# Fusing Vector engine steps in the Newton reciprocal square root and in both layer norms

A Trainium2 kernel in raw Bass, reviewed for correctness before it was run.

## The reference

~~~python
import math
import jax, jax.numpy as jnp
from jax import lax
import numpy as np
D_MODEL = 1024
BATCH = 1
SEQ = 256
DEPTH = 2
MOBA_HEADS = 8
MOBA_HEAD_DIM = 64
MOBA_WIDTH = MOBA_HEADS * MOBA_HEAD_DIM
MOBA_BLOCK = 256
MOBA_TOPK = 3
ROPE_THETA = 10000.0
RET_HEADS = 4
RET_QK_DIM = 128
RET_V_DIM = 256
RET_QK_WIDTH = RET_HEADS * RET_QK_DIM
RET_V_WIDTH = RET_HEADS * RET_V_DIM
RET_CHUNK = 256
PEER_N_KEYS = 128
PEER_N_EXPERTS = PEER_N_KEYS * PEER_N_KEYS
PEER_HEADS = 8
PEER_KEY_DIM = 256
PEER_TOPK = 16
PEER_TOKEN_CHUNK = 128
DN_ALPHA = (2.0 * DEPTH) ** 0.25
DN_BETA = (8.0 * DEPTH) ** -0.25
LN_EPS = 1e-5
NEG = -1e30
IN_SIZES = (MOBA_WIDTH, MOBA_WIDTH, MOBA_WIDTH, RET_QK_WIDTH, RET_QK_WIDTH, RET_V_WIDTH, RET_V_WIDTH, D_MODEL, D_MODEL)
IN_WIDTH = sum(IN_SIZES)
SPLIT_POINTS = tuple(int(v) for v in np.cumsum(IN_SIZES)[:-1])
kernel_name = 'hybrid_moba_retnet_peer_deepnorm'
def layer_norm(x, g, b):
    xf = x.astype(jnp.float32)
    mu = xf.mean(-1, keepdims=True)
    var = jnp.square(xf - mu).mean(-1, keepdims=True)
    return ((xf - mu) * lax.rsqrt(var + LN_EPS) * g.astype(jnp.float32) + b.astype(jnp.float32)).astype(x.dtype)
def group_norm(y):
    yf = y.astype(jnp.float32)
    mu = yf.mean(-1, keepdims=True)
    var = jnp.square(yf - mu).mean(-1, keepdims=True)
    return ((yf - mu) * lax.rsqrt(var + LN_EPS)).astype(y.dtype)
def rope_half(x, pos):
    d = x.shape[-1]
    inv = ROPE_THETA ** (-jnp.arange(0, d, 2, dtype=jnp.float32) / d)
    ang = pos[:, None] * inv[None, :]
    cos, sin = jnp.cos(ang), jnp.sin(ang)
    x1, x2 = x[..., : d // 2], x[..., d // 2:]
    return jnp.concatenate([x1 * cos - x2 * sin, x2 * cos + x1 * sin], axis=-1).astype(x.dtype)
def rotate_retnet(x, pos):
    d = x.shape[-1]
    inv = 1.0 / (ROPE_THETA ** jnp.linspace(0.0, 1.0, d // 2, dtype=jnp.float32))
    ang = pos[:, None] * inv[None, :]
    cos, sin = jnp.cos(ang), jnp.sin(ang)
    x1, x2 = x[..., 0::2], x[..., 1::2]
    return jnp.stack([x1 * cos - x2 * sin, x2 * cos + x1 * sin], axis=-1).reshape(x.shape).astype(x.dtype)
def moba_attention(q, k, v):
    B, H, S, d = q.shape
    nb = S // MOBA_BLOCK
    scale = d ** -0.5
    kb = k.reshape(B, H, nb, MOBA_BLOCK, d)
    vb = v.reshape(B, H, nb, MOBA_BLOCK, d)
    qb = jnp.moveaxis(q.reshape(B, H, nb, MOBA_BLOCK, d), 2, 0)
    k_mean = kb.astype(jnp.float32).mean(axis=3)
    n_sel = min(MOBA_TOPK, nb)
    causal = jnp.tril(jnp.ones((MOBA_BLOCK, MOBA_BLOCK), dtype=bool))
    b_ix = jnp.arange(B)[:, None, None, None]
    h_ix = jnp.arange(H)[None, :, None, None]
    blk_ids = jnp.arange(nb)
    slot_ids = jnp.arange(n_sel)
    def one_block(args):
        i, q_i = args
        gate = jnp.einsum('bhld,bhnd->bhln', q_i.astype(jnp.float32), k_mean)
        gate = jnp.where(blk_ids < i, gate, NEG)
        _, top_idx = lax.top_k(gate, n_sel)
        valid = slot_ids < i
        k_sel = kb[b_ix, h_ix, top_idx]
        v_sel = vb[b_ix, h_ix, top_idx]
        s_sel = jnp.einsum('bhld,bhlrkd->bhlrk', q_i, k_sel).astype(jnp.float32) * scale
        s_sel = jnp.where(valid[:, None], s_sel, NEG).reshape(B, H, MOBA_BLOCK, n_sel * MOBA_BLOCK)
        k_own = lax.dynamic_index_in_dim(kb, i, axis=2, keepdims=False)
        v_own = lax.dynamic_index_in_dim(vb, i, axis=2, keepdims=False)
        s_own = jnp.einsum('bhld,bhkd->bhlk', q_i, k_own).astype(jnp.float32) * scale
        s_own = jnp.where(causal, s_own, NEG)
        p = jax.nn.softmax(jnp.concatenate([s_sel, s_own], axis=-1), axis=-1).astype(v.dtype)
        p_sel = p[..., : n_sel * MOBA_BLOCK].reshape(B, H, MOBA_BLOCK, n_sel, MOBA_BLOCK)
        p_own = p[..., n_sel * MOBA_BLOCK:]
        return (jnp.einsum('bhlrk,bhlrkd->bhld', p_sel, v_sel)
                + jnp.einsum('bhlk,bhkd->bhld', p_own, v_own))
    out = lax.map(one_block, (blk_ids, qb))
    return jnp.moveaxis(out, 0, 2).reshape(B, H, S, d)
def retention(q, k, v):
    B, H, S, dk = q.shape
    dv = v.shape[-1]
    C = RET_CHUNK
    nc = S // C
    log_g = jnp.log(1.0 - 2.0 ** (-5.0 - jnp.arange(H, dtype=jnp.float32)))
    k = k * (dk ** -0.5)
    qc = q.reshape(B, H, nc, C, dk)
    kc = k.reshape(B, H, nc, C, dk)
    vc = v.reshape(B, H, nc, C, dv)
    pos = jnp.arange(C, dtype=jnp.float32)
    diff = pos[:, None] - pos[None, :]
    decay = jnp.where(diff >= 0, jnp.exp(log_g[:, None, None] * jnp.maximum(diff, 0.0)), 0.0)
    scores = jnp.einsum('bhncd,bhnmd->bhncm', qc, kc) * decay[None, :, None]
    y_inner = jnp.einsum('bhncm,bhnme->bhnce', scores, vc)
    k_decay = jnp.exp(log_g[:, None] * (C - 1.0 - pos))
    q_decay = jnp.exp(log_g[:, None] * (pos + 1.0))
    chunk_decay = jnp.exp(log_g * C)
    kv = jnp.einsum('bhncd,bhnce->nbhde', kc * k_decay[None, :, None, :, None], vc)
    def step(state, kv_n):
        return state * chunk_decay[None, :, None, None] + kv_n, state
    _, prev = lax.scan(step, jnp.zeros((B, H, dk, dv), kv.dtype), kv)
    y_cross = jnp.einsum('bhncd,nbhde->bhnce', qc, prev) * q_decay[None, :, None, :, None]
    return (y_inner + y_cross).reshape(B, H, S, dv)
def token_mixer(x, w_in, w_moba_out, w_ret_out, w_out):
    B, S, _ = x.shape
    pad = (-S) % MOBA_BLOCK
    Sp = S + pad
    proj = jnp.einsum('bsd,de->bse', x, w_in)
    q_a, k_a, v_a, q_r, k_r, v_r, g_r, gate_a, gate_r = jnp.split(proj, SPLIT_POINTS, axis=-1)
    def to_heads(t, n_heads):
        t = jnp.pad(t, ((0, 0), (0, pad), (0, 0)))
        return t.reshape(B, Sp, n_heads, -1).transpose(0, 2, 1, 3)
    pos = jnp.arange(Sp, dtype=jnp.float32)
    qa = rope_half(to_heads(q_a, MOBA_HEADS), pos)
    ka = rope_half(to_heads(k_a, MOBA_HEADS), pos)
    va = to_heads(v_a, MOBA_HEADS)
    y_a = moba_attention(qa, ka, va)[:, :, :S]
    y_a = y_a.transpose(0, 2, 1, 3).reshape(B, S, MOBA_WIDTH)
    qr = rotate_retnet(to_heads(q_r, RET_HEADS), pos)
    kr = rotate_retnet(to_heads(k_r, RET_HEADS), pos)
    vr = to_heads(v_r, RET_HEADS)
    y_r = group_norm(retention(qr, kr, vr)[:, :, :S])
    y_r = y_r.transpose(0, 2, 1, 3).reshape(B, S, RET_V_WIDTH)
    y_r = jax.nn.silu(g_r) * y_r
    branch_a = jnp.einsum('bse,ed->bsd', y_a, w_moba_out)
    branch_r = jnp.einsum('bse,ed->bsd', y_r, w_ret_out)
    merged = jax.nn.sigmoid(gate_a) * branch_a + jax.nn.sigmoid(gate_r) * branch_r
    return jnp.einsum('bsd,de->bse', merged, w_out)
def peer_ffn(x, w_query, sub_keys, expert_u, expert_v):
    B, S, D = x.shape
    L = PEER_TOKEN_CHUNK
    xt = x.reshape((B * S) // L, L, D)
    def one_chunk(xc):
        q = jnp.einsum('ld,de->le', xc, w_query).reshape(L, PEER_HEADS, 2, PEER_KEY_DIM // 2)
        s = jnp.einsum('lhpd,pkd->lhpk', q, sub_keys).astype(jnp.float32)
        s_top, i_top = lax.top_k(s, PEER_TOPK)
        cand_s = (s_top[:, :, 0, :, None] + s_top[:, :, 1, None, :]).reshape(L, PEER_HEADS, PEER_TOPK * PEER_TOPK)
        cand_i = (i_top[:, :, 0, :, None] * PEER_N_KEYS + i_top[:, :, 1, None, :]).reshape(L, PEER_HEADS, PEER_TOPK * PEER_TOPK)
        fin_s, fin_pos = lax.top_k(cand_s, PEER_TOPK)
        fin_i = jnp.take_along_axis(cand_i, fin_pos, axis=-1)
        g = jax.nn.softmax(fin_s, axis=-1).astype(xc.dtype)
        u = expert_u[fin_i]
        h = jax.nn.gelu(jnp.einsum('ld,lhkd->lhk', xc, u))
        v = expert_v[fin_i]
        return jnp.einsum('lhk,lhkd->ld', g * h, v)
    return lax.map(one_chunk, xt).reshape(B, S, D)
def setup_inputs(seed: int = 0) -> dict:
    key = jax.random.key(seed)
    ks = jax.random.split(key, 14)
    f32 = jnp.float32
    offsets = np.concatenate([[0], np.cumsum(IN_SIZES)])
    col_scale = np.ones((IN_WIDTH,), np.float32)
    col_scale[offsets[2]:offsets[3]] = DN_BETA
    col_scale[offsets[5]:offsets[6]] = DN_BETA
    x = jax.random.normal(ks[0], (BATCH, SEQ, D_MODEL), f32)
    w_in = jax.random.normal(ks[1], (DEPTH, D_MODEL, IN_WIDTH), f32) * (D_MODEL ** -0.5) * jnp.asarray(col_scale)
    w_moba_out = jax.random.normal(ks[2], (DEPTH, MOBA_WIDTH, D_MODEL), f32) * (MOBA_WIDTH ** -0.5) * DN_BETA
    w_ret_out = jax.random.normal(ks[3], (DEPTH, RET_V_WIDTH, D_MODEL), f32) * (RET_V_WIDTH ** -0.5) * DN_BETA
    w_out = jax.random.normal(ks[4], (DEPTH, D_MODEL, D_MODEL), f32) * (D_MODEL ** -0.5) * DN_BETA
    ln1_g = 1.0 + 0.02 * jax.random.normal(ks[5], (DEPTH, D_MODEL), f32)
    ln1_b = 0.02 * jax.random.normal(ks[6], (DEPTH, D_MODEL), f32)
    peer_w_query = jax.random.normal(ks[7], (DEPTH, D_MODEL, PEER_HEADS * PEER_KEY_DIM), f32) * (D_MODEL ** -0.5)
    peer_sub_keys = jax.random.normal(ks[8], (DEPTH, 2, PEER_N_KEYS, PEER_KEY_DIM // 2), f32) * ((PEER_KEY_DIM // 2) ** -0.5)
    peer_u = jax.random.normal(ks[9], (DEPTH, PEER_N_EXPERTS, D_MODEL), f32) * (D_MODEL ** -0.5)
    peer_v = jax.random.normal(ks[10], (DEPTH, PEER_N_EXPERTS, D_MODEL), f32) * DN_BETA
    ln2_g = 1.0 + 0.02 * jax.random.normal(ks[11], (DEPTH, D_MODEL), f32)
    ln2_b = 0.02 * jax.random.normal(ks[12], (DEPTH, D_MODEL), f32)
    return {'x': x, 'w_in': w_in, 'w_moba_out': w_moba_out, 'w_ret_out': w_ret_out, 'w_out': w_out,
            'ln1_g': ln1_g, 'ln1_b': ln1_b, 'peer_w_query': peer_w_query, 'peer_sub_keys': peer_sub_keys,
            'peer_u': peer_u, 'peer_v': peer_v, 'ln2_g': ln2_g, 'ln2_b': ln2_b}
def reference(x, w_in, w_moba_out, w_ret_out, w_out, ln1_g, ln1_b, peer_w_query, peer_sub_keys,
              peer_u, peer_v, ln2_g, ln2_b):
    for l in range(DEPTH):
        mix = token_mixer(x, w_in[l], w_moba_out[l], w_ret_out[l], w_out[l])
        x = layer_norm(DN_ALPHA * x + mix, ln1_g[l], ln1_b[l])
        ffn = peer_ffn(x, peer_w_query[l], peer_sub_keys[l], peer_u[l], peer_v[l])
        x = layer_norm(DN_ALPHA * x + ffn, ln2_g[l], ln2_b[l])
    return x
_drawn_inputs = setup_inputs
def setup_inputs(seed=0):
    import zlib
    import numpy as np
    out = dict(_drawn_inputs(seed))
    spreads = {}
    factors = {}
    for name, (base, spread) in spreads.items():
        noise = np.random.default_rng([zlib.crc32(name.encode()), seed]).standard_normal(out[name].shape)
        drawn = base * np.exp(spread * noise) if base else spread * noise
        out[name] = __import__('jax').numpy.asarray(drawn.astype(out[name].dtype))
    for name, factor in factors.items():
        out[name] = (out[name] * factor).astype(out[name].dtype)
    return out
~~~

## The kernel before

This version passed the check below.

Parts that the change does not touch are left out, as marked.

~~~python
from contextlib import ExitStack
import concourse.bass as bass
from concourse import mybir
F32 = mybir.dt.float32
R32 = mybir.dt.float32r
I32 = mybir.dt.int32
U32 = mybir.dt.uint32
ALU = mybir.AluOpType
ACT = mybir.ActivationFunctionType
AX_X = mybir.AxisListType.X
P = 128
D = 1024
KD = D // P
SEQ = 256
NT = SEQ // P
DEPTH = 2
IN_WIDTH = 6656
BLK = 512
MH, MD = 8, 64
RH, RK, RV = 4, 128, 256
PH, PK, NKEY, NSEL = 8, 128, 128, 16
NEXP = NKEY * NKEY
ALPHA = (2.0 * DEPTH) ** 0.25
EPS = 1e-5
SCALE = MD ** -0.5
GELU_C = 0.7978845608028654
GELU_A = 0.044715
LOWEST = -3.0e38
HEADS = NT * PH
UNITS = ([("in", n) for n in range(IN_WIDTH // BLK)]
         + [("moba", 0), ("ret", 0), ("ret", 1)]
         + [("query", n) for n in range(4)])
N_IN = IN_WIDTH // BLK
W_RING = 2
UNIT = KD * BLK
SPLIT = [k for k, (kind, _) in enumerate(UNITS) if kind in ("in", "ret")]
QUARTERS = 4
GRANULE = UNIT // QUARTERS
G_RING = 3
N_GRAN = len(SPLIT) * QUARTERS
FIRST_GATE = 9
N_WHOLE = len(UNITS) - len(SPLIT)
assert len(UNITS) % W_RING == 0
W_TURN = 16 * len(UNITS) // W_RING
U_RING = 8
DIAGS = 4
QUERY_STEPS = ([(hp, (0,)) for hp in range(4)] + [(hp, (1,)) for hp in range(4)]
               + [(hp, (0, 1)) for hp in range(4, 2 * PH)])
FIRST_EXP = 7
IDX_BUFS = 3
assert (HEADS - 1) % IDX_BUFS == 0
D_FILLS = ([(b, t) for b in ("q_a", "k_a", "q_r") for t in range(NT)]
# ... lines 53 to 60 left out
A_FILLS = ([("xT", t, g) for t in range(NT) for g in range(2)]
# ... lines 62 to 70 left out
IN_BLOCKS = (("d", "q_a"), ("d", "k_a"), ("a", "v_a"), ("d", "q_r"), ("d", "k_r"), ("a", "v_r0"), ("a", "v_r1"),
             ("d", "g_r0"), ("d", "g_r1"))
def granule_end(n):
# ... lines 74 to 82 left out
    kind, name = IN_BLOCKS[r]
    return kind, (D_FILLS if kind == "d" else A_FILLS).index((name, NT - 1)) + 1
N_G_USED = 3 * FIRST_GATE + 2 * (len(SPLIT) - FIRST_GATE)
ND, NA = len(D_FILLS), len(A_FILLS)
assert ND % 4 == 0 and NA % 4 == 0
CONSTS = {}
# ... lines 89 to 93 left out
N_CONST = _at
def build(nc, x, w_in, w_moba_out, w_ret_out, w_out, ln1_g, ln1_b, peer_w_query, peer_sub_keys,
          peer_u, peer_v, ln2_g, ln2_b, consts, out):
    ctx = ExitStack()
    with ctx:
        def sb(name, cols, dt=F32):
            return ctx.enter_context(nc.sbuf_tensor(name, [P, cols], dt))
        def sem(name):
            return ctx.enter_context(nc.semaphore(name))
# ... lines 103 to 159 left out
        sc1 = sc1.rearrange("p (h n) -> p h n", h=RH)
        lnp = lnp_sb[:, :].rearrange("p (i n) -> p i n", i=2)
        qT_ring, key_T, diags, cur, cur2, cand, cand2, onehot = cut(
            y_sb, (2 * SEQ, 2 * NKEY, DIAGS * P, 2 * NKEY, 2 * NKEY, NSEL * NSEL, NSEL * NSEL, 2 * NSEL * NSEL))
# ... lines 164 to 170 left out
        v_rows = arena[:, U_RING * D:].rearrange("p (r n) -> p r n", r=U_RING)
        (negmax, rsum, rinv, stats, mv, nv, ny, nt, lbase, top, tidxf, fs, posf, picked, gexp, gsum, ginv, gh, hd,
         hx, hth, wts) = cut(small, (16, 16, 16, 48, 16, 8, 8, 8, 1, 32, 32, 16, 32, 32, 16, 1, 1, 16, 16, 16, 16, 16))
        stats = stats.rearrange("p (n c) -> p n c", c=6)
        mv = mv.rearrange("p (n c) -> p n c", c=2)
        top = top.rearrange("p (q k) -> p q k", q=2)
        tidxf = tidxf.rearrange("p (q k) -> p q k", q=2)
# ... lines 178 to 183 left out
        banks = ctx.enter_context(nc.psum_tensor("banks", [P, 8, BLK], F32))
        acc = banks[:, 4:6, :]
        x_ps = banks[:, 6:8, :].rearrange("p a n -> p (a n)")
        def d_bank(*name):
# ... lines 188 to 205 left out
        exp_ready = sem("exp_ready")
        ln1_done = sem("ln1_done")
        ln2_done = sem("ln2_done")
        q_full, q_used = sem("q_full"), sem("q_used")
        s_full, s_used = sem("s_full"), sem("s_used")
# ... lines 211 to 222 left out
        v_used = sem("v_used")
        acc_free = sem("acc_free")
        out_done = sem("out_done")
        u_flat = peer_u.rearrange("l e d -> (l e) d")
# ... lines 227 to 233 left out
        def granule(n):
            (r, q), slot = divmod(n, QUARTERS), n % G_RING
            w = unit(*UNITS[SPLIT[r]])
            if r < FIRST_GATE:
                part, inner = w[:, 2 * q:2 * q + 2, :], BLK
            else:
                part, inner = w[:, :, q * P:(q + 1) * P], P
            hi, lo = (g[:, slot * GRANULE:(slot + 1) * GRANULE].rearrange("p (k n) -> p k n", n=inner)
# ... lines 242 to 245 left out
        def head_of(t, g, c):
            return g + 2 * c if t == 0 else 4 * (g // 2) + g % 2 + 2 * c
        block = ctx.enter_context(nc.Block())
        @block.sync
        def _(sp):
            sp.dma_start(xs, x[0].rearrange("(t p) n -> p t n", p=P)).then_inc(const_in, 16)
            sp.dma_start(ident, consts[:, 0:P]).then_inc(const_in, 16)
            with sp.Fori(0, DEPTH) as l:
                sp.wait_ge(v_used, l * HEADS * NSEL + 1)
                for k, (kind, n) in enumerate(UNITS):
                    w = {"in": w_in, "moba": w_moba_out, "ret": w_ret_out, "query": peer_w_query}[kind]
                    cols = slice(0, D) if kind == "moba" else slice(n * BLK, (n + 1) * BLK)
                    src = w[l, :, cols].rearrange("(k p) n -> p k n", p=P)
                    before = k - W_RING
                    if before in SPLIT:
                        sp.wait_ge(lo_done, l * N_GRAN + QUARTERS * (SPLIT.index(before) + 1))
                    else:
                        whole = before + 1 - (sum(split <= before for split in SPLIT) if before >= 0 else 0)
                        sp.wait_ge(w_used, l * N_WHOLE + N_WHOLE + whole)
                    sp.dma_start(unit(kind, n), src).then_inc(w_in_sem[k % W_RING], 16)
# ... lines 266 to 273 left out
            for t in range(NT):
                sp.wait_ge(ln2_done, NT * (DEPTH - 1) + t + 2)
                sp.dma_start(out[0, t * P:(t + 1) * P, :], xs[:, t, :]).then_inc(out_done, 16)
            sp.wait_ge(out_done, 16 * NT)
        @block.gpsimd
        def _(pool):
            def u_gather(i, b, j):
                pool.wait_ge(u_used, i * NSEL + j + 1)
                pool.sem_inc(order, 1)
                pool.indirect_dma_start(u_rows[:, j % U_RING, :], None, u_flat,
                                        bass.IndirectOffsetOnAxis(ap=idx[b][:, j:j + 1], axis=0)
                                        ).then_inc(u_in[j % U_RING], 16)
            def v_gather(i, b, j):
                pool.wait_ge(v_used, i * NSEL + j + 1)
                pool.sem_inc(order, 1)
                pool.indirect_dma_start(v_rows[:, j % U_RING, :], None, v_flat,
                                        bass.IndirectOffsetOnAxis(ap=idx[b][:, j:j + 1], axis=0)
                                        ).then_inc(v_in[j % U_RING], 16)
# ... lines 292 to 297 left out
            with pool.Fori(0, DEPTH) as l:
                for n in range(N_GRAN):
                    w, hi, lo = granule(n)
                    pool.wait_ge(hi_done, l * N_GRAN + n + 1)
                    pool.sem_inc(order, 1)
                    pool.tensor_tensor(lo, w, hi.bitcast(F32), ALU.subtract).then_inc(lo_done, 1)
                take(l * HEADS, 0)
                for j in range(NSEL):
                    u_gather(l * HEADS, 0, j)
                with pool.Fori(1, HEADS, IDX_BUFS) as h:
                    for step in range(IDX_BUFS):
                        b = (1 + step) % IDX_BUFS
                        i = l * HEADS + h + step
                        take(i, b)
                        for j in range(NSEL):
# ... lines 313 to 317 left out
        def _(pe):
# ... lines 319 to 321 left out
            with pe.Fori(0, DEPTH) as l:
# ... lines 323 to 336 left out
                def transposes(tiles, bank):
                    for c, tile in enumerate(tiles):
                        last = pe.transpose(bank[:, c * P:(c + 1) * P], tile, ident)
                    return last
                pe.wait_ge(ln2_done, l * NT + 1)
                for t in range(NT):
                    for g in range(2):
# ... lines 344 to 351 left out
                def block_(kind, n, name):
                    start, full = (d_start, d_full) if kind == "d" else (a_start, a_full)
                    bank = [start(name, t) for t in range(NT)]
                    for q in range(QUARTERS):
# ... lines 356 to 450 left out
                for b in range(4):
                    for c in range(QUARTERS):
# ... lines 453 to 458 left out
                        for k in range(KD):
                            last = split_product(o, (hi[:, k, :], lo[:, k, :]), (xh[:, k, :], xl[:, k, :]),
                                                 k == 0, k == KD - 1)
                        last.then_inc(a_full if c % 2 else g_used, 1)
                d_ready("yr", 1, 1)
                for t in range(NT):
# ... lines 465 to 482 left out
                for hf in range(2):
                    for c in range(QUARTERS):
# ... lines 485 to 490 left out
                        for k in range(KD):
                            last = split_product(o, (hi[:, k, :], lo[:, k, :]), (xh[:, k, :], xl[:, k, :]),
                                                 k == 0, k == KD - 1)
                        last.then_inc(d_full if c % 2 else g_used, 1)
                d_ready("br", 1, 1, 1)
                for t in range(NT):
# ... lines 497 to 503 left out
                def x1_transposes(t):
                    pe.wait_ge(ln1_done, l * NT + t + 1)
                    for g in range(2):
                        bank = a_start("x1T", t, g)
# ... lines 508 to 547 left out
                for c in range(NT):
                    pe.wait_ge(acc_free, l * NT + c + 1)
                    for hf in range(2):
                        pe.matmul(acc[:, hf, :], alpha_i, xs[:, c, hf * BLK:(hf + 1) * BLK], start=True, stop=False)
                    def sum_head(i, closes=False):
                        for j in range(NSEL):
                            pe.wait_ge(diag_done, i * NSEL + j + 2)
                            pe.wait_ge(v_in[j % U_RING], i * (16 * NSEL // U_RING) + 16 * (j // U_RING + 1))
                            for hf in range(2):
                                last = pe.matmul(acc[:, hf, :], diags[:, j % DIAGS, :],
                                                 v_rows[:, j % U_RING, hf * BLK:(hf + 1) * BLK],
                                                 start=False, stop=closes and j == NSEL - 1)
# ... lines 560 to 564 left out
        def _(act):
# ... lines 566 to 573 left out
            with act.Fori(0, DEPTH) as l:
# ... lines 575 to 581 left out
                def norm_parameters(*prms):
                    for n, prm in enumerate(prms):
                        act.dma_start(lnp[:, n, :], prm[l].partition_broadcast(P)).then_inc(lnp_in, 16)
                def hi_parts(first, end):
                    for n in range(first, end):
# ... lines 587 to 595 left out
                hi_parts(0, 1)
                act.wait_ge(ln2_done, l * NT + 1)
                norm_parameters(ln1_g, ln1_b)
                def split_transposed(name, whole):
                    for t in range(NT):
                        for g in range(2):
                            at = (slice(None), slice(4 * g, 4 * g + 4), slice(t * P, (t + 1) * P))
                            bank = four(a_wait(name, t, g))
                            act.activation(xh[at], bank, ACT.Copy)
# ... lines 605 to 653 left out
                    for g in range(2):
                        copy(dst[:, 4 * g:4 * g + 4, t * P:(t + 1) * P], four(a_wait(name, t, g)), a_used)
                split_transposed("yrT", yrT)
                hi_parts(QUARTERS * N_IN, N_GRAN)
                nq, ns = 2 + len(QUERY_STEPS), len(QUERY_STEPS)
                transposed("x1T", xT, 0)
                for q in range(2):
                    act.wait_ge(q_full, l * nq + q + 1)
                    copy(key_T[:, q, :], banks[:, q, 0:NKEY], q_used)
                by_head = scores.rearrange("p (c h k) -> p c h k", c=NT, k=NKEY)
                def query_out(n):
                    chunks = QUERY_STEPS[n][1]
                    tok = slice(chunks[0] * P, (chunks[-1] + 1) * P)
                    act.wait_ge(q_full, l * nq + 2 + n + 1)
                    if n >= 2:
                        act.wait_ge(s_full, l * ns + n - 1)
                    copy(qT_ring[:, n % 2, tok], banks[:, n % 2, tok], q_used)
                def scores_out(n):
                    hp, chunks = QUERY_STEPS[n]
                    cs = slice(chunks[0], chunks[-1] + 1)
                    act.wait_ge(s_full, l * ns + n + 1)
                    copy(by_head[:, cs, hp, :],
                         banks[:, 2 + n % 2, 0:NT * NKEY].rearrange("p (c k) -> p c k", c=NT)[:, cs, :], s_used)
                def final_exp(i):
                    act.wait_ge(sel_done, i + 1)
                    act.activation(gexp, fs, ACT.Exp, bias=negmax[:, 0:1], accum_out=gsum).then_inc(fexp_done, 1)
                def tanh_of(i):
                    act.wait_ge(pre_done, i + 1)
                    act.activation(hth, hx, ACT.Tanh, scale=GELU_C).then_inc(tanh_done, 1)
                def diagonals(i):
                    for j in range(NSEL):
                        act.wait_ge(v_used, i * NSEL + j + 1 + U_RING - DIAGS)
                        act.activation(diags[:, j % DIAGS, :], ident, ACT.Copy,
                                       scale=wts[:, j:j + 1]).then_inc(diag_done, 1)
                for n in range(ns):
                    if n == 4:
                        transposed("x1T", xT, 1)
                        norm_parameters(ln2_g, ln2_b)
                    query_out(n)
                    if n >= 1:
                        scores_out(n - 1)
                    if n == FIRST_EXP:
                        final_exp(l * HEADS)
                scores_out(ns - 1)
                act.drain().then_inc(s_used, 2)
                with act.Fori(0, HEADS - 1) as h:
                    i = l * HEADS + h
                    tanh_of(i)
                    act.wait_ge(wts_done, i + 1)
                    final_exp(i + 1)
                    diagonals(i)
                last = l * HEADS + HEADS - 1
                tanh_of(last)
                act.wait_ge(wts_done, last + 1)
                diagonals(last)
        @block.vector
        def _(dve):
            def settle():
                dve.drain()
            def rsqrt(n, eps, gain):
                v, y, t = nv[:, 0:n], ny[:, 0:n], nt[:, 0:n]
                settle()
                dve.tensor_scalar(v, mv[:, 0:n, 1], eps, None, ALU.add)
                settle()
                dve.tensor_scalar(t.bitcast(I32), v.bitcast(I32), 1, None, ALU.logical_shift_right)
                settle()
                dve.tensor_scalar(y.bitcast(I32), t.bitcast(I32), -1.0, float(0x5F3759DF), ALU.mult, ALU.add)
                settle()
                for step in range(3):
                    dve.tensor_tensor(t, y, y, ALU.mult)
                    settle()
                    dve.tensor_tensor(t, t, v, ALU.mult)
                    settle()
                    g = gain if step == 2 else 1.0
                    dve.tensor_scalar(t, t, -0.5 * g, 1.5 * g, ALU.mult, ALU.add)
                    settle()
                    dve.tensor_tensor(y, y, t, ALU.mult)
                    settle()
            dve.memset(lbase, 0.0)
            dve.sem_inc(d_used, 4)
            dve.sem_inc(ln2_done, 1)
            dve.sem_inc(u_used, U_RING)
            dve.sem_inc(acc_free, 1)
            dve.sem_inc(idx_taken, 1)
            dve.wait_ge(const_in, 32)
            with dve.Fori(0, DEPTH) as l:
                def d_wait(*name):
                    dve.wait_ge(d_full, l * ND + D_FILLS.index(name) + 1)
                    return d_bank(*name)
                def rope(src, t, heads, view, cos, sin):
                    bank = d_wait(src, t)
                    o = rot[:, rot_slot(src, t), :]
                    n = BLK // heads
                    cosb = cos[:, t, :].unsqueeze(1).to_broadcast([P, heads, n])
                    dve.tensor_tensor(o.rearrange("p (h c) -> p h c", h=heads),
                                      bank.rearrange("p (h c) -> p h c", h=heads), cosb, ALU.mult)
                    s = sin[:, t, :].unsqueeze(1).to_broadcast([P, heads, n])
                    for half in range(2):
                        dve.tensor_tensor(view(t512[:, :].rearrange("p (h c) -> p h c", h=heads), half),
                                          view(bank.rearrange("p (h c) -> p h c", h=heads), 1 - half),
                                          view(s, half), ALU.mult)
                    settle()
                    dve.tensor_tensor(o, o, t512[:, :], ALU.add).then_inc(d_used, 1)
                    settle()
                def halves(a, half):
                    n = a.shape[-1] // 2
                    return a[:, :, half * n:(half + 1) * n]
                def pairs(a, half):
                    return a[:, :, half::2]
                def lo_parts(name, whole):
                    for t in range(NT):
                        for g in range(2):
                            at = (slice(None), slice(4 * g, 4 * g + 4), slice(t * P, (t + 1) * P))
                            dve.wait_ge(a_used, l * NA + A_FILLS.index((name, t, g)) + 5)
                            dve.tensor_tensor(xl[at], whole[at], xh[at].bitcast(F32),
                                              ALU.subtract).then_inc(xl_done, 1)
                lo_parts("xT", xT)
                dve.wait_ge(tables_in, 16)
                for t in range(NT):
                    rope("q_a", t, MH, halves, cos_a, sin_a)
                for t in range(NT):
                    rope("k_a", t, MH, halves, cos_a, sin_a)
                dve.wait_ge(a_full, l * NA + A_FILLS.index(("qaT", 1)) + 1)
                for t in range(NT):
                    rope("q_r", t, RH, pairs, cos_r, sin_r)
                for t, p, per in ((0, p0, 4), (1, p1, 2)):
                    keys = (t + 1) * P
                    m = mask[:, (1 - t) * P:2 * P].unsqueeze(1).to_broadcast([P, per, keys])
                    for g in range(MH // per):
                        bank = d_wait(f"s{t}", g)
                        first = head_of(t, g, 0)
                        dve.scalar_tensor_tensor(p[:, first:first + 2 * per - 1:2, :],
                                                 bank.rearrange("p (h k) -> p h k", h=per), SCALE, m,
                                                 ALU.mult, ALU.add).then_inc(d_used, 1)
                    settle()
                    dve.tensor_reduce(negmax[:, t * MH:(t + 1) * MH], p, AX_X, ALU.max,
                                      negate=True).then_inc(max_ready, 1)
                dve.wait_ge(a_full, l * NA + A_FILLS.index(("kaT", 1)) + 1)
                for t in range(NT):
                    rope("k_r", t, RH, pairs, cos_r, sin_r)
                for g in range(2):
                    bank = d_wait("sc0", g)
                    dve.tensor_tensor(sc0[:, 2 * g:2 * g + 2, :], bank.rearrange("p (h n) -> p h n", h=2),
                                      decay[:, 2 * g:2 * g + 2, :], ALU.mult).then_inc(d_used, 1)
                for g in range(2):
                    bank = d_wait("sc1", g)
                    dve.tensor_tensor(sc1[:, 2 * g:2 * g + 2, :],
                                      bank[:, 0:2 * P].rearrange("p (h n) -> p h n", h=2),
                                      decay[:, 2 * g:2 * g + 2, 0:P], ALU.mult).then_inc(d_used, 1)
                for hf in range(2):
                    for t in range(NT):
                        o = gr[:, t, hf * BLK:(hf + 1) * BLK]
                        dve.wait_ge(th_ready, l * 2 * NT + hf * NT + t + 1)
                        dve.scalar_tensor_tensor(o, o, 1.0, d_wait(f"g_r{hf}", t), ALU.add,
                                                 ALU.mult).then_inc(d_used, 1)
                dve.reciprocal(rinv, rsum)
                settle()
                for t in range(NT):
                    bank = d_wait("ya", t)
                    r = rinv[:, t * MH:(t + 1) * MH].unsqueeze(2).to_broadcast([P, MH, MD])
                    dve.tensor_tensor(ya[:, t, :].rearrange("p (h c) -> p h c", h=MH),
                                      bank.rearrange("p (h c) -> p h c", h=MH), r, ALU.mult).then_inc(d_used, 1)
                for t in range(NT):
                    for h in range(RH):
                        bank = d_wait("yr", t, h // 2)
                        dve.bn_stats(stats[:, t * RH + h, :], bank[:, (h % 2) * RV:(h % 2 + 1) * RV])
                settle()
                for n in range(NT * RH):
                    dve.bn_aggr(mv[:, n, :], stats[:, n, :])
                rsqrt(NT * RH, EPS, 0.5)
                for t in range(NT):
                    for h in range(RH):
                        n = t * RH + h
                        bank = d_bank("yr", t, h // 2)
                        o = gr[:, t, h * RV:(h + 1) * RV]
                        tmp = t512[:, (h % 2) * RV:(h % 2 + 1) * RV]
                        read = dve.tensor_scalar(tmp, bank[:, (h % 2) * RV:(h % 2 + 1) * RV], mv[:, n, 0:1],
                                                 ny[:, n:n + 1], ALU.subtract, ALU.mult)
                        settle()
                        done = dve.tensor_tensor(o, o, tmp, ALU.mult)
                        if h % 2:
                            done.then_inc(d_used, 1)
                            settle()
                lo_parts("yrT", yrT)
                dve.wait_ge(a_used, l * NA + A_FILLS.index(("gate", 3, 1)) + 5)
                dve.wait_ge(a_full, l * NA + A_FILLS.index(("krT", 1)) + 1)
                for which in range(2):
                    for hf in range(2):
                        for g in range(2):
                            c = 4 * hf + 2 * g
                            o = mergedT[:, c:c + 2, :]
                            b = d_wait("br", which, hf, g).rearrange("p (c s) -> p c s", c=2)
                            gate = gT[:, KD * which + c:KD * which + c + 2, :]
                            if which == 0:
                                dve.scalar_tensor_tensor(o, gate, 1.0, b, ALU.add, ALU.mult).then_inc(d_used, 1)
                            else:
                                o2 = t512[:, :].rearrange("p (c s) -> p c s", c=2)
                                dve.scalar_tensor_tensor(o2, gate, 1.0, b, ALU.add, ALU.mult)
                                settle()
                                dve.tensor_tensor(o, o, o2, ALU.add).then_inc(d_used, 1)
                                settle()
                dve.wait_ge(lnp_in, 64 * l + 32)
                for t in range(NT):
                    for hf in range(2):
                        o = xs[:, t, hf * BLK:(hf + 1) * BLK]
                        dve.scalar_tensor_tensor(o, o, 2.0 * ALPHA, d_wait("mix", hf, t), ALU.mult,
                                                 ALU.add).then_inc(d_used, 1)
                        settle()
                        dve.bn_stats(stats[:, hf, :], o)
                    settle()
                    dve.bn_aggr(mv[:, 0, :], stats[:, 0:2, :])
                    rsqrt(1, 4.0 * EPS, 1.0)
                    o = xs[:, t, :]
                    dve.tensor_scalar(o, o, mv[:, 0, 0:1], ny[:, 0:1], ALU.subtract, ALU.mult)
                    settle()
                    dve.tensor_tensor(o, o, lnp[:, 0, :], ALU.mult)
                    settle()
                    dve.tensor_tensor(o, o, lnp[:, 1, :], ALU.add).then_inc(ln1_done, 1)
                settle()
                def select(i, h, fresh=None):
                    if fresh is not None:
                        dve.wait_ge(s_used, l * (len(QUERY_STEPS) + 2) + fresh)
                    dve.tensor_copy(cur.rearrange("p q k -> p (q k)"), scores[:, bass.ds(h * 2 * NKEY, 2 * NKEY)])
                    settle()
                    for q in range(2):
                        dve.max(top[:, q, 0:8], cur[:, q, :])
                    settle()
                    for q in range(2):
                        dve.max_index(tidx[:, q, 0:8], top[:, q, 0:8], cur[:, q, :])
                        dve.match_replace(cur2[:, q, :], top[:, q, 0:8], cur[:, q, :], LOWEST)
                    settle()
                    for q in range(2):
                        dve.max(top[:, q, 8:16], cur2[:, q, :])
                    settle()
                    for q in range(2):
                        dve.max_index(tidx[:, q, 8:16], top[:, q, 8:16], cur2[:, q, :])
                    pair = [P, NSEL, NSEL]
                    dve.tensor_tensor(cand.rearrange("p (a b) -> p a b", a=NSEL),
                                      top[:, 0, :].unsqueeze(2).to_broadcast(pair),
                                      top[:, 1, :].unsqueeze(1).to_broadcast(pair), ALU.add)
                    settle()
                    dve.wait_ge(fexp_done, i + 1)
                    dve.tensor_copy(tidxf, tidx)
                    dve.max(fs[:, 0:8], cand)
                    settle()
                    dve.max_index(pos[:, 0:8], fs[:, 0:8], cand)
                    dve.match_replace(cand2, fs[:, 0:8], cand, LOWEST)
                    settle()
                    dve.max(fs[:, 8:16], cand2)
                    dve.tensor_scalar(negmax[:, 0:1], fs[:, 0:1], -1.0, None, ALU.mult)
                    settle()
                    dve.max_index(pos[:, 8:16], fs[:, 8:16], cand2)
                    settle()
                    dve.tensor_scalar(pos2[:, 0, :], pos, 4, None, ALU.logical_shift_right)
                    dve.tensor_scalar(pos2[:, 1, :], pos, NSEL - 1, None, ALU.bitwise_and)
                    settle()
                    dve.tensor_copy(posf, pos2)
                    settle()
                    for q in range(2):
                        dve.tensor_tensor(onehot4[:, q, :, :], posf[:, q, :].unsqueeze(2).to_broadcast(pair),
                                          iota.unsqueeze(1).to_broadcast(pair), ALU.is_equal)
                    settle()
                    for q in range(2):
                        dve.tensor_tensor(onehot4[:, q, :, :], onehot4[:, q, :, :],
                                          tidxf[:, q, :].unsqueeze(1).to_broadcast(pair), ALU.mult)
                    settle()
                    dve.tensor_reduce(picked, onehot4, AX_X, ALU.add)
                    settle()
                    dve.tensor_scalar(picked[:, 0, :], picked[:, 0, :], float(NKEY), lbase, ALU.mult, ALU.add)
                    settle()
                    dve.wait_ge(idx_taken, i + 1)
                    dve.tensor_tensor(idx_next, picked[:, 0, :], picked[:, 1, :], ALU.add).then_inc(sel_done, 1)
                def dots(i):
                    for j in range(NSEL):
                        dve.wait_ge(u_in[j % U_RING], i * (16 * NSEL // U_RING) + 16 * (j // U_RING + 1))
                        row = u_rows[:, j % U_RING, :]
                        dve.tensor_tensor_reduce(out=row, in0=row, in1=x_ps, scale=1.0, scalar=0.0, op0=ALU.mult,
                                                 op1=ALU.add, accum_out=hd[:, j:j + 1]).then_inc(u_used, 1)
                    settle()
                def weights(i):
                    dve.tensor_tensor(hx, hd, hd, ALU.mult)
                    dve.wait_ge(fexp_done, i + 2)
                    dve.reciprocal(ginv, gsum)
                    settle()
                    dve.tensor_scalar(hx, hx, GELU_A, 1.0, ALU.mult, ALU.add)
                    dve.tensor_scalar(gh, gexp, ginv, 0.5, ALU.mult, ALU.mult)
                    settle()
                    dve.tensor_tensor(hx, hx, hd, ALU.mult).then_inc(pre_done, 1)
                    dve.tensor_tensor(gh, gh, hd, ALU.mult)
                    settle()
                    dve.wait_ge(tanh_done, i + 1)
                    dve.wait_ge(diag_done, i * NSEL + 1)
                    dve.scalar_tensor_tensor(wts, hth, 1.0, gh, ALU.add, ALU.mult).then_inc(wts_done, 1)
                def dot_operand(c):
                    dve.tensor_copy(x_ps, xs[:, c, :])
                    settle()
                def second_norm(c):
                    dve.wait_ge(lnp_in, 64 * l + 64)
                    dve.wait_ge(v_used, (l * HEADS + (c + 1) * PH) * NSEL + U_RING)
                    for hf in range(2):
                        dve.bn_stats(stats[:, hf, :], acc[:, hf, :])
                    settle()
                    dve.bn_aggr(mv[:, 0, :], stats[:, 0:2, :])
                    rsqrt(1, EPS, 1.0)
                    o = xs[:, c, :]
                    dve.tensor_scalar(o, acc.rearrange("p a n -> p (a n)"), mv[:, 0, 0:1], ny[:, 0:1],
                                      ALU.subtract, ALU.mult).then_inc(acc_free, 1)
                    settle()
                    dve.tensor_tensor(o, o, lnp[:, 0, :], ALU.mult)
                    settle()
                    dve.tensor_tensor(o, o, lnp[:, 1, :], ALU.add).then_inc(ln2_done, 1)
                base = l * HEADS
                select(base, 0, fresh=4)
                dve.wait_ge(a_used, l * NA + NA + 4)
                dot_operand(0)
                select(base + 1, 1, fresh=6)
                dots(base)
                weights(base)
                with dve.Fori(1, PH) as h:
                    select(base + h + 1, h + 1, fresh=2 * h + 10)
                    dots(base + h)
                    weights(base + h)
                dot_operand(1)
                select(base + PH + 1, PH + 1)
                dots(base + PH)
                weights(base + PH)
                second_norm(0)
                with dve.Fori(PH + 1, HEADS - 1) as h:
                    select(base + h + 1, h + 1)
                    dots(base + h)
                    weights(base + h)
                dots(base + HEADS - 1)
                weights(base + HEADS - 1)
                second_norm(1)
                dve.tensor_scalar(lbase, lbase, float(NEXP), None, ALU.add)
                settle()
def shape_constants():
    import numpy as np
    f = np.float32
    c = np.zeros((P, N_CONST), f)
    def put(name, a):
        o, w = CONSTS[name]
        c[:, o:o + w] = np.asarray(a).reshape(P, w)
    put("ident", np.eye(P))
    put("alpha_i", ALPHA * np.eye(P))
    q, k = np.arange(P)[:, None], np.arange(P)[None, :]
    put("mask", np.concatenate([np.zeros((P, P)), np.where(k <= q, 0.0, -1e30)], 1))
    log_g = np.log(1.0 - 2.0 ** (-5.0 - np.arange(RH)))
    diff = np.arange(SEQ)[None, None, :] - np.arange(P)[:, None, None]
    put("decay", np.where(diff >= 0, np.exp(log_g[None, :, None] * np.maximum(diff, 0)), 0.0) * RK ** -0.5)
    pos = (np.arange(NT)[None, :, None] * P + np.arange(P)[:, None, None]).astype(f)
    ang = pos * (f(10000.0) ** (-np.arange(0, MD, 2, dtype=f) / f(MD)))
    put("cos_a", np.concatenate([np.cos(ang), np.cos(ang)], -1))
    put("sin_a", np.concatenate([-np.sin(ang), np.sin(ang)], -1))
    ang = pos * (f(1.0) / f(10000.0) ** np.linspace(0.0, 1.0, RK // 2, dtype=f))
    put("cos_r", np.repeat(np.cos(ang), 2, -1))
    put("sin_r", np.stack([-np.sin(ang), np.sin(ang)], -1))
    put("iota", np.broadcast_to(np.arange(NSEL), (P, NSEL)))
    return c
def kernel(**inputs):
    import numpy as np
    import concourse.bacc as bacc
    from concourse.bass_utils import run_bass_kernel_spmd as run
    names = ["x", "w_in", "w_moba_out", "w_ret_out", "w_out", "ln1_g", "ln1_b", "peer_w_query", "peer_sub_keys",
             "peer_u", "peer_v", "ln2_g", "ln2_b"]
    nc = bacc.Bacc("TRN2", target_bir_lowering=False, num_devices=1)
    arrays = {f"in_{n}": np.ascontiguousarray(inputs[n]) for n in names}
    arrays["in_consts"] = shape_constants()
    args = [nc.dram_tensor(n, a.shape, mybir.dt.from_np(a.dtype), kind="ExternalInput").ap()
            for n, a in arrays.items()]
    out = nc.dram_tensor("out", (1, SEQ, D), F32, kind="ExternalOutput").ap()
    build(nc, *args, out)
    return run(nc, [arrays], core_ids=[0]).results[0]["out"]
~~~

## The change

The change shortens the dependent chain of Vector instructions in each normalisation. `rsqrt` folds the factor -0.5 into `v` once, so each Newton step becomes one product and one `scalar_tensor_tensor` computing `(t + 1.5) * y`; for a single column, both multiplications fit in one `tensor_scalar` with pointer scalars. Each layer norm applies its affine part in two passes over the row, `(o - mean) * g` and then `o * rstd + b`, where it used three.

~~~diff
--- before.py
+++ after.py
@@ -717,18 +717,22 @@
                 settle()
                 dve.tensor_scalar(t.bitcast(I32), v.bitcast(I32), 1, None, ALU.logical_shift_right)
                 settle()
                 dve.tensor_scalar(y.bitcast(I32), t.bitcast(I32), -1.0, float(0x5F3759DF), ALU.mult, ALU.add)
+                dve.tensor_scalar(v, v, -0.5, None, ALU.mult)
                 settle()
                 for step in range(3):
-                    dve.tensor_tensor(t, y, y, ALU.mult)
-                    settle()
-                    dve.tensor_tensor(t, t, v, ALU.mult)
-                    settle()
-                    g = gain if step == 2 else 1.0
-                    dve.tensor_scalar(t, t, -0.5 * g, 1.5 * g, ALU.mult, ALU.add)
-                    settle()
-                    dve.tensor_tensor(y, y, t, ALU.mult)
+                    if n == 1:
+                        dve.tensor_scalar(t, y, y, v, ALU.mult, ALU.mult)
+                    else:
+                        dve.tensor_tensor(t, y, y, ALU.mult)
+                        settle()
+                        dve.tensor_tensor(t, t, v, ALU.mult)
+                    settle()
+                    dve.scalar_tensor_tensor(y, t, 1.5, y, ALU.add, ALU.mult)
+                    settle()
+                if gain != 1.0:
+                    dve.tensor_scalar(y, y, gain, None, ALU.mult)
                     settle()
             dve.memset(lbase, 0.0)
             dve.sem_inc(d_used, 4)
             dve.sem_inc(ln2_done, 1)
@@ -863,13 +867,11 @@
                     settle()
                     dve.bn_aggr(mv[:, 0, :], stats[:, 0:2, :])
                     rsqrt(1, 4.0 * EPS, 1.0)
                     o = xs[:, t, :]
-                    dve.tensor_scalar(o, o, mv[:, 0, 0:1], ny[:, 0:1], ALU.subtract, ALU.mult)
-                    settle()
-                    dve.tensor_tensor(o, o, lnp[:, 0, :], ALU.mult)
-                    settle()
-                    dve.tensor_tensor(o, o, lnp[:, 1, :], ALU.add).then_inc(ln1_done, 1)
+                    dve.scalar_tensor_tensor(o, o, mv[:, 0, 0:1], lnp[:, 0, :], ALU.subtract, ALU.mult)
+                    settle()
+                    dve.scalar_tensor_tensor(o, o, ny[:, 0:1], lnp[:, 1, :], ALU.mult, ALU.add).then_inc(ln1_done, 1)
                 settle()
                 def select(i, h, fresh=None):
                     if fresh is not None:
                         dve.wait_ge(s_used, l * (len(QUERY_STEPS) + 2) + fresh)
@@ -955,14 +957,12 @@
                     settle()
                     dve.bn_aggr(mv[:, 0, :], stats[:, 0:2, :])
                     rsqrt(1, EPS, 1.0)
                     o = xs[:, c, :]
-                    dve.tensor_scalar(o, acc.rearrange("p a n -> p (a n)"), mv[:, 0, 0:1], ny[:, 0:1],
-                                      ALU.subtract, ALU.mult).then_inc(acc_free, 1)
-                    settle()
-                    dve.tensor_tensor(o, o, lnp[:, 0, :], ALU.mult)
-                    settle()
-                    dve.tensor_tensor(o, o, lnp[:, 1, :], ALU.add).then_inc(ln2_done, 1)
+                    dve.scalar_tensor_tensor(o, acc.rearrange("p a n -> p (a n)"), mv[:, 0, 0:1], lnp[:, 0, :],
+                                             ALU.subtract, ALU.mult).then_inc(acc_free, 1)
+                    settle()
+                    dve.scalar_tensor_tensor(o, o, ny[:, 0:1], lnp[:, 1, :], ALU.mult, ALU.add).then_inc(ln2_done, 1)
                 base = l * HEADS
                 select(base, 0, fresh=4)
                 dve.wait_ge(a_used, l * NA + NA + 4)
                 dot_operand(0)
~~~

## The check

The check is the build for the chip, then a run in the instruction-level simulator with its race detector on. The run must end, and the outputs must be finite and agree with the reference within bounds. The ways it can end:

A. it passes
B. a data race: two accesses to the same memory (SBUF, PSUM or DRAM) that nothing orders, a PSUM bank conflict among them
C. a semaphore race: a wait that different increments can meet, or an increment or clear that is not ordered with a wait and can change what the wait sees
D. deadlock or hang: instructions wait on each other for ever, whether the build finds the cycle, the simulator stops, or the run times out
E. NaN or inf turns up in an output or on the way
F. wrong values: finite, but they differ from the reference by more than the check allows
G. a read of memory that was never written or still holds another tile's data, or an access out of bounds
H. the build refuses the kernel: no space, an operand or instruction that the hardware rules do not allow, or a check of the builder such as low-precision accumulation
I. the chip stops the program with an error

## The review, before the run

**Newton algebra.** After `dve.tensor_scalar(v, v, -0.5, None, ALU.mult)`, `v` holds -0.5(var+eps). Then `t = y*y*v` and `y = (t + 1.5) * y`, which is the old `y * (1.5 - 0.5*v*y*y)`. Scaling by -0.5 is exact, so for gain 1.0 the roundings match the old code. Gain 0.5 is now a final power-of-two multiply, which is also exact. The bit trick reads `v` before it is rescaled, and a `settle()` stands between the shift and the rescale.

**Order inside `rsqrt`.** The rescale of `v` follows the write of `y` with no drain between. The `y` instruction reads `t` and writes `y`, while the rescale touches only `v`, so they share no bytes. The next `settle()` covers both before step 0.
- For `n == 1`, `tensor_scalar(t, y, y, v, ...)` reads settled `y` and `v`, and a drain follows before `scalar_tensor_tensor(y, t, 1.5, y, ...)`. Another drain ends the step.
- For `n == 8`, the kept inner `settle()` separates the two products, and the shared one precedes the update.
- The gain multiply has its own drain. With gain 1.0, the drain ending step 2 covers `y`.

The Vector engine page of the Trainium skill warns that a same-engine read after write is unsafe without ordering. Every such pair here has a drain.

**Scratch lifetime.** `nv`, `ny` and `nt` are 8-column cuts of `small`; n is 8 or 1. The first instruction of every call rebuilds `v`, so leaving it as -0.5v harms nothing. `ny` is now read by the last instruction of each norm instead of the first. The next write of `ny` lies after several drains, both for t=1 of the first norm and for the following `select`/`dots` stretch.

**Layer norm algebra.** `scalar_tensor_tensor` is `(in0 op0 scalar) op1 in1`, as the existing `(o + 1.0) * bank` use shows. The first pass gives `(o - mean) * g`; the second gives `o * rstd + b`. This equals the old formula apart from rounding order. A drain separates the passes. In-place `o` is elementwise with identical patterns.

**Semaphores.** `ln1_done` and `ln2_done` still increment once, on the last write of `xs`. `acc_free` still increments once per chunk, on the last instruction that reads `acc`; the earlier `bn_stats` reads are drained.
- `acc_free` starts at 1. PE waits for `l * NT + c + 1`: 1, 2, 3, 4, met by the initial value and then one increment per norm.
- `ln2_done` reaches 5, and SP waits for 4 and 5.

**`lnp` reuse.** `g` is now read in the first pass, and `lnp_in` is awaited before it: `64 * l + 32` before the first norm and `64 * l + 64` at the head of `second_norm`. ACT overwrites `lnp` with the ln2 parameters only after `transposed("x1T", xT, 1)`, whose PE side waits for both `ln1_done` increments. The next layer's ln1 load waits for `ln2_done` at `l * NT + 1`, which is 3 for l=1. Both norms that read `lnp` are then finished.

**Operand rules.** The fused second-norm pass has one PSUM tensor input (`acc`, 1024 contiguous columns over banks 4 and 5, as before) and one SBUF input. The PSUM page of the Trainium skill limits a Vector instruction to one PSUM tensor input, and this obeys it. Pointer scalars are fp32 `[P, 1]`; the two in the new `tensor_scalar` share a dtype. All operands start at partition 0. A PSUM `in0` with an SBUF `in1` already occurs in the `p[...]` scoring step.

**Uninitialised reads and shapes.** Every scratch column read is written earlier in the same call. `lnp[:, k, :]` and `o` are both `[P, 1024]`.

**Least trusted place.** The new rounding order in the first norm feeds the expert top-k. Differences are around 1e-7 relative. Over 256 × 8 × 2 = 4096 selections, a flip needs a tie almost that close at rank 16, so one is unlikely.

Chances: A 94%, B 1%, C 0.5%, D 0.5%, E 0.5%, F 2%, G 0.5%, H 1%, I 0%.

Forecast: A

## The result

The version passed the check.

## Which parts matter

Each of these was run through the same check:

- the change without its part at lines 721 to 730 (from `settle()`) of the kernel before: passed the check
- the change without its part at lines 867 to 871 (from `dve.tensor_scalar(o, o, mv[:, 0, 0:1], ny[:, 0:1], ALU.subtract, ALU.m`) of the kernel before: passed the check
- the change without its part at lines 959 to 964 (from `dve.tensor_scalar(o, acc.rearrange("p a n -> p (a n)"), mv[:, 0, 0:1],`) of the kernel before: passed the check

## Why

**What the runs decide.** The whole change passes, and so does each version with one of its three parts left out. The new `rsqrt` therefore does not depend on either rewritten norm, and the rewritten norms do not need the new `rsqrt`. No part repairs another.

**The Newton rewrite.** The seed needs the positive bits of var+eps, so the integer shift must read `v` before it becomes negative. The order is the shift, `settle()`, the write of `y`, then `dve.tensor_scalar(v, v, -0.5, None, ALU.mult)`. The `y` write and the rescale share no bytes, and the next `settle()` covers both. Moving the rescale above the shift would put a sign bit into the shift and ruin the seed (not run).

From there `(t + 1.5) * y` is the old step. The factor -0.5 is a negated power of two, so folding it into `v` changes no rounding if the fused multiplications round to fp32 between steps. The gain of 0.5, used only by the eight-column call, is now `dve.tensor_scalar(y, y, gain, None, ALU.mult)` with a drain after it. Omitting it would double the normalised retention output (not run).

**The pointer scalars.** For one column, `dve.tensor_scalar(t, y, y, v, ALU.mult, ALU.mult)` takes `y` and `v` as `[P, 1]` scalars that earlier Vector instructions wrote. A drain precedes it in every step: the one after the rescale in the first, the one closing the previous step in the others. The Vector engine page of the Trainium skill reports that a per-partition scalar read straight after its write, with no semaphore between, is stale on trn2, so these drains carry weight. For eight columns the values differ along the row, which one scalar per partition cannot express. The `else` branch keeps two tensor products with a drain between.

**The norms.** With `(in0 op0 scalar) op1 in1`, the two passes give `(o - mean) * g` and then `o * rstd + b`, with a `settle()` between. This equals the old formula except for rounding order.

`ny[:, 0:1]` is now read by the last pass. Its next write in the first norm comes at the seed of the next token tile's `rsqrt`, after several drains. `lnp[:, 1, :]` is still read last, by the instruction that increments `ln1_done` or `ln2_done`. The Scalar engine reloads `lnp` for the second norm only after the transposes of tile 1, which come after `pe.wait_ge(ln1_done, l * NT + t + 1)`. The next layer's load waits for `ln2_done` at `l * NT + 1`, which is 3 for `l` = 1: the initial 1 and two norms.

**The accumulator.** `acc_free` sits on the first fused pass, the last instruction that reads `acc`. It starts at 1 and rises once per second norm, against the Tensor engine's waits of 1, 2, 3 and 4. Had the increment moved up to `bn_stats`, the next chunk's `start=True` matmul could have overwritten `acc` before that pass read it (not run).

**What is not settled.** No run removes a single drain, so which of them the check needs is not shown. The size of the rounding change, and how close any expert selection came to flipping, are not shown either: only that the outputs stayed within bounds.

## On a chip

The simulator pass leaves open whether the chip rounds between the two operations of each fused instruction as assumed here, and whether any near-tied expert choice then falls differently; nothing shown settles this. Ordering rests on `dve.drain()` between dependent steps; the PSUM page of the Trainium skill says a drain waits for the engine to go fully idle. Any gain in time was not measured.

## The review in hindsight

The forecast was right. The deciding step was pairing every written scratch column with its next reader and finding the drain between, together with the remark that the bit trick reads `v` before it is rescaled. The check that `acc_free` stays on the last reader of `acc`, with its values counted against the waits, closed the main race.

One estimate is too narrow. The review says "Over 256 × 8 × 2 = 4096 selections, a flip needs a tie almost that close at rank 16". Each selection in `select` makes three cuts at rank 16: one for each of the two sub-key lists and one over `cand`. That is 12288 cuts.

The review also names only the first norm as feeding the top-k. The second norm of the first layer produces the `xs` from which the second layer's selections follow. The forecast stands, since the run passed, but the exposure is larger than stated.

## What to carry to other kernels

When a constant is folded into a scratch value, check that every reader of the old value comes first, above all one that reads its bits as an integer. A `[P, 1]` value used as a scalar by the next Vector instruction needs explicit ordering, because the skill's measurements on trn2 show stale reads without it.
